# A change to a kernel

A Trainium2 kernel in raw Bass. Each change is traced through the code before it is run; then its result is given, and at the end why.

## The inputs

From the reference program:

~~~python
D_MODEL = 1024
BATCH = 1
SEQ = 256
DEPTH = 1
HEAD_DIM = D_MODEL // 8
DN_HEADS = 4
DN_DK = HEAD_DIM
DN_DV = HEAD_DIM
DN_CONV = 4
DN_CHUNK = 64
FOX_HEADS = 4
FOX_HD = HEAD_DIM
FOX_BLOCK = 128
MOE_EXPERTS = 32
MOE_TOPK = 4
MOE_FF = D_MODEL
MOE_BLOCK = 128
SWIGLU_LIMIT = 7.0
SWIGLU_ALPHA = 1.702
N_MOD = 6
RMS_EPS = 1e-6
L2_EPS = 1e-6
DN_QKV = DN_HEADS * (2 * DN_DK + DN_DV)
DN_W = DN_HEADS * DN_DV
FOX_W = FOX_HEADS * FOX_HD
IN_SIZES = (DN_QKV, DN_W, DN_HEADS, DN_HEADS, 3 * FOX_W, FOX_HEADS, D_MODEL, D_MODEL)
N_IN = sum(IN_SIZES)
kernel_name = "hybrid_deltanet_fox_moe_adaln"
_drawn_inputs = setup_inputs
def setup_inputs(seed: int = 0) -> dict:
    key = jax.random.key(seed)
    ks = jax.random.split(key, 24)
    f32 = jnp.float32
    nrm = jax.random.normal
    x = nrm(ks[0], (BATCH, SEQ, D_MODEL), f32)
    c = nrm(ks[1], (BATCH, D_MODEL), f32)
    w_ada = nrm(ks[2], (DEPTH, D_MODEL, N_MOD * D_MODEL), f32) * (0.5 * D_MODEL ** -0.5)
    b_ada = 0.02 * nrm(ks[3], (DEPTH, N_MOD * D_MODEL), f32)
    g_norm1 = 1.0 + 0.02 * nrm(ks[4], (DEPTH, D_MODEL), f32)
    w_in = nrm(ks[5], (DEPTH, D_MODEL, N_IN), f32) * D_MODEL ** -0.5
    conv_w = nrm(ks[6], (DEPTH, DN_CONV, DN_QKV), f32) * DN_CONV ** -0.5
    a_log = jnp.log(jax.random.uniform(ks[7], (DEPTH, DN_HEADS), f32, 1.0, 16.0))
    dt = jnp.exp(jax.random.uniform(ks[8], (DEPTH, DN_HEADS), f32, math.log(1e-3), math.log(1e-1)))
    dt_bias = jnp.log(jnp.expm1(dt))
    g_onorm = 1.0 + 0.02 * nrm(ks[9], (DEPTH, DN_DV), f32)
    b_fgate = jax.random.uniform(ks[10], (DEPTH, FOX_HEADS), f32, 1.0, 4.0)
    w_o_delta = nrm(ks[11], (DEPTH, DN_W, D_MODEL), f32) * DN_W ** -0.5
    w_o_fox = nrm(ks[12], (DEPTH, FOX_W, D_MODEL), f32) * FOX_W ** -0.5
    w_out = nrm(ks[13], (DEPTH, D_MODEL, D_MODEL), f32) * D_MODEL ** -0.5
    g_norm2 = 1.0 + 0.02 * nrm(ks[14], (DEPTH, D_MODEL), f32)
    w_router = nrm(ks[15], (DEPTH, D_MODEL, MOE_EXPERTS), f32) * D_MODEL ** -0.5
    b_router = 0.01 * nrm(ks[16], (DEPTH, MOE_EXPERTS), f32)
    w_gate_up = nrm(ks[17], (DEPTH, MOE_EXPERTS, D_MODEL, 2 * MOE_FF), f32) * D_MODEL ** -0.5
    b_gate_up = 0.01 * nrm(ks[18], (DEPTH, MOE_EXPERTS, 2 * MOE_FF), f32)
    w_down = nrm(ks[19], (DEPTH, MOE_EXPERTS, MOE_FF, D_MODEL), f32) * MOE_FF ** -0.5
    b_down = 0.01 * nrm(ks[20], (DEPTH, MOE_EXPERTS, D_MODEL), f32)
    g_final = 1.0 + 0.02 * nrm(ks[21], (D_MODEL,), f32)
    return {"x": x, "c": c, "w_ada": w_ada, "b_ada": b_ada, "g_norm1": g_norm1, "w_in": w_in,
            "conv_w": conv_w, "a_log": a_log, "dt_bias": dt_bias, "g_onorm": g_onorm, "b_fgate": b_fgate,
            "w_o_delta": w_o_delta, "w_o_fox": w_o_fox, "w_out": w_out, "g_norm2": g_norm2,
            "w_router": w_router, "b_router": b_router, "w_gate_up": w_gate_up, "b_gate_up": b_gate_up,
            "w_down": w_down, "b_down": b_down, "g_final": g_final}
def setup_inputs(seed=0):
    import zlib
    import numpy as np
    out = dict(_drawn_inputs(seed))
    spreads = {}
    factors = {'g_norm1': 2.874,
     'g_onorm': 4.882,
     'b_gate_up': 55.644,
     'b_down': 64.0,
     'g_final': 7.412,
     'g_norm2': 6.842,
     'b_router': 7.585}
    for name, (base, spread) in spreads.items():
        noise = np.random.default_rng([zlib.crc32(name.encode()), seed]).standard_normal(out[name].shape)
        drawn = base * np.exp(spread * noise) if base else spread * noise
        out[name] = __import__('jax').numpy.asarray(drawn.astype(out[name].dtype))
    for name, factor in factors.items():
        out[name] = (out[name] * factor).astype(out[name].dtype)
    return out
~~~

## The kernel

This version passes the check below. Parts that the changes do not touch are left out, as marked.

~~~python
from contextlib import ExitStack
import concourse.bass as bass
from concourse import mybir
F32 = mybir.dt.float32
U32 = mybir.dt.uint32
ALU = mybir.AluOpType
ACT = mybir.ActivationFunctionType
AX = mybir.AxisListType
P = 128
BIG = 1e30
def mask_columns():
    kept = [("ident", P), ("iota_slot", 64), ("iota_expert", 32), ("rms_eps", 1), ("ones", P), ("before", P)]
# ... lines 13 to 23 left out
def layer_kernel(nc, x, c, w_ada, b_ada, g_norm1, w_in, conv_w, a_log, dt_bias, g_onorm, b_fgate,
                 w_o_delta, w_o_fox, w_out, g_norm2, w_router, b_router, w_gate_up, b_gate_up,
                 w_down, b_down, g_final, kept_masks, early_masks, out):
    T, D = x.shape[1], x.shape[2]
    KD = D // P
    TT = T // P
    HD = g_onorm.shape[1]
    H = a_log.shape[1]
    CH = 64
# ... lines 33 to 38 left out
    SCALE = float(HD) ** -0.5
# ... lines 40 to 42 left out
    NSTREAM = 8
    LEVELS = 6
# ... lines 45 to 52 left out
    with ExitStack() as ctx:
# ... lines 54 to 56 left out
        ps = ctx.enter_context(nc.psum_tensor("ps", [P, 8, 512], F32))
        sems = {}
        def S(name):
            if name not in sems:
                sems[name] = ctx.enter_context(nc.semaphore(name))
            return sems[name]
# ... lines 63 to 82 left out
        mod = keep(o + 128, 48)
# ... lines 84 to 91 left out
        merged = keep(4096, 2048).rearrange("p (k n) -> p k n", k=KD)
# ... lines 93 to 97 left out
        fox_p0 = keep(0, 512).rearrange("p (h n) -> p h n", h=H)
        fox_p1 = keep(512, 1024).rearrange("p (h n) -> p h n", h=H)
        fox_e0 = keep(2048, 512).rearrange("p (h n) -> p h n", h=H)
        fox_e1 = keep(2560, 1024).rearrange("p (h n) -> p h n", h=H)
        fox_pt0 = keep(2048, 1024).rearrange("p (h n) -> p h n", h=H)
        fox_pt1 = keep(3072, 512).rearrange("p (h n) -> p h n", h=H)
        gates = arena(0, 4096).rearrange("p (m n) -> p m n", n=T)
# ... lines 105 to 108 left out
        qn, kn, vT = qkv[:, 0:4, :], qkv[:, 4:8, :], qkv[:, 8:12, :]
        fqk = arena(11300, 2048).rearrange("p (m n) -> p m n", n=T)
        fv = arena(13348, 1024).rearrange("p (t n) -> p t n", t=TT)
# ... lines 112 to 116 left out
        attn_t = arena(21412, 1024).rearrange("p (t h n) -> p t h n", t=TT, h=H)
# ... lines 118 to 121 left out
        Xm = arena(16292, 1024).rearrange("p (t h n) -> p t h n", t=TT, h=H)
# ... lines 123 to 125 left out
        u_sb = dec_l
        w_t = dec_a
        state = Lm[:, 0]
        vnew = Mm
        o_sb = Rm
        exg = keep(o + 1193, 1024).rearrange("p (h n) -> p h n", h=H)
        oaT = arena(12324, 1024).rearrange("p (h n) -> p h n", h=H)
        obT = arena(11300, 1024).rearrange("p (h n) -> p h n", h=H)
# ... lines 134 to 139 left out
        ident = km("ident")
# ... lines 141 to 153 left out
        eg = sm(16).rearrange("p (h n) -> p h n", h=H)
        A1, A2 = sm(8), sm(8)
        fmax, fsum = sm(8).rearrange("p (t h) -> p t h", t=TT), sm(8).rearrange("p (t h) -> p t h", t=TT)
# ... lines 157 to 173 left out
        def vec(name, i=0, n=1):
            return vecs[:, BCVEC[name] + i:BCVEC[name] + i + n]
# ... lines 176 to 182 left out
        def wait_past_first(eng, sem, count):
            if not (isinstance(count, int) and count == 0):
                eng.wait_ge(sem, count)
        def bank(b, a=0, n=512):
            return ps[:, b, a:a + n]
# ... lines 188 to 191 left out
            return win3[:, :, col:col + 256], ("p (k n) -> p k n", dict(k=KD))
        def rows_unit(w, r0, kk):
            return (w[0, r0:r0 + kk * P, :].rearrange("(k p) n -> p k n", p=P), ("p (k n) -> p k n", dict(k=kk)))
        UNITS = [("ada0", k, ada_unit(0, k)) for k in range(KD)]
        UNITS += [("dn", u, win_unit(256 * u)) for u in range(6)]
        UNITS += [("fqk", u, win_unit(COL_FOX + 256 * u)) for u in range(4)]
        UNITS += [("fv", u, win_unit(COL_FOX + 2 * W + 256 * u)) for u in range(2)]
        UNITS += [("z", u, win_unit(COL_Z + 256 * u)) for u in range(2)]
# ... lines 200 to 207 stand in the diff
        def unit_sb(n):
            return ring[:, n % NSTREAM, :]
        def unit_arrived(pe, name, i):
            n = UNIT_AT[(name, i)]
            pe.wait_ge(S(f"slot_in{n % NSTREAM}"), 16 * (n // NSTREAM + 1))
            return unit_sb(n)
        STREAMED = [16 * len(range(k, NUNITS, NSTREAM)) for k in range(NSTREAM)] + [0] * 12
        def expert_chunk_sem(u):
# ... lines 216 to 218 left out
        def _(sp):
            def stream(n):
                _, _, (src, view) = UNITS[n]
                if n >= NSTREAM:
                    sp.wait_ge(S("unit_used"), n - NSTREAM + 1)
# ... lines 224 to 226 left out
                sp.dma_start(dst, src).then_inc(S(f"slot_in{n % NSTREAM}"), 16)
            stream(0)
            sp.dma_start(masks_kept, kept_masks).then_inc(S("small_in"), 16)
            sp.dma_start(vrows[0:8, :], c[0].rearrange("(k p) -> k p", p=P)).then_inc(S("small_in"), 16)
            sp.dma_start(vrows[8:56, :], b_ada[0].rearrange("(k p) -> k p", p=P)).then_inc(S("small_in"), 16)
            sp.dma_start(vrows[56:64, :], g_norm1[0].rearrange("(k p) -> k p", p=P)).then_inc(S("small_in"), 16)
            sp.dma_start(vrows[64:72, :], g_norm2[0].rearrange("(k p) -> k p", p=P)).then_inc(S("small_in"), 16)
            sp.dma_start(vrows[72:120, :], conv_w[0].rearrange("j (k p) -> (j k) p", p=P)).then_inc(S("small_in"), 16)
            sp.dma_start(vrows[120:121, :], g_onorm).then_inc(S("small_in"), 16)
            sp.dma_start(xtok, x[0].rearrange("(t p) d -> p t d", p=P)).then_inc(S("x_in"), 16)
            for n in range(1, NUNITS):
                stream(n)
            def load_gu(e, par, k):
                sp.dma_start(ring[:, par * KD + k, :], w_gate_up[0, e, k * P:(k + 1) * P, :]).then_inc(
                    expert_chunk_sem(par * KD + k), 16)
            def load_dn(e, j):
                sp.dma_start(ring[:, 16 + j, :].rearrange("p (k n) -> p k n", k=2),
                             w_down[0, e, j * 256:(j + 1) * 256, :].rearrange("(k p) n -> p k n", p=P)).then_inc(
                    expert_chunk_sem(16 + j), 16)
# ... lines 246 to 254 stand in the diff
                load_gu(1, 1, k)
            sp.wait_ge(S("out_ps"), 4)
            for k in (2, 3, 4, 5):
                load_gu(0, 0, k)
            for k in range(4, KD):
                load_gu(1, 1, k)
            def next_gu(I, i, par, ks=range(KD)):
                for k in ks:
                    sp.wait_ge(S("gu_used"), I * 16 + (par * KD - 16 + k + 1))
                    load_gu(i * 2 + par, par, k)
            def next_dn(I, i, par):
                for j in range(4):
                    sp.wait_ge(S("dn_used"), I * 8 + (par * 4 - 4 + j + 1))
# ... lines 268 to 289 left out
            sp.wait_ge(S("gu_used"), n * (16 * PAIRS) + (16 * PAIRS - 8))
            sp.dma_start(flat[:, 0:1024], g_final.partition_broadcast(P)).then_inc(S("gfin_in"), 16)
        @block.tensor
        def _(pe):
            def mm(dst, lhsT, rhs, start, stop):
                return pe.matmul(dst, lhsT, rhs, start=start, stop=stop, skip_group_check=True)
            pe.wait_ge(S("small_in"), 112)
            pe.transpose(bank(7, 0, 121), vrows[0:121, :], ident[0:121, 0:121]).then_inc(S("vecs_t"), 1)
# ... lines 298 to 303 left out
            def ada(part, b, ks=range(KD)):
                for k in ks:
                    w = unit_arrived(pe, f"ada{part}", k)
                    for q in range(4):
                        last = mm(ps[32 * q:32 * q + 32, b, :], cb[:, k, :], w[:, 512 * q:512 * q + 512],
                                  k == 0, k == KD - 1)
                    last.then_inc(S("unit_used"), 1)
            def mod_transposes(part, b):
                pe.wait_ge(S("mod_rows_sb"), part + 1)
                for s in range(4):
                    last = pe.transpose(bank(b, s * P, P), mod_rows[:, s * P:(s + 1) * P], ident)
                last.then_inc(S("mod_cols_ps"), 1)
            pe.wait_ge(S("cb_ready"), 1)
            ada(0, 4, range(5))
            pe.wait_ge(S("xsq_ready"), 1)
            for k in range(KD):
                last = mm(bank(5, 0, T), km("ones"), tmp.rearrange("p (k n) -> p k n", k=KD)[:, k, :],
                          k == 0, k == KD - 1)
            last.then_inc(S("xss_ps"), 1)
            ada(0, 4, range(5, KD))
# ... lines 324 to 344 stand in the diff
            for k in range(KD):
                last = mm(ps[0:12, 2, 0:T], wsmall[:, k, :], hT[:, k, :], k == 0, k == KD - 1)
            last.then_inc(S("small_ps"), 1)
            project("fqk", 0)
            pe.wait_ge(S("small_t_ready"), 1)
            for t in range(TT):
                last = pe.transpose(bank(2, 256 + 12 * t, 12), small_t[0:12, t * P:(t + 1) * P], ident[0:12, 0:12])
            last.then_inc(S("small_ps"), 1)
            project("fqk", 1)
# ... lines 354 to 405 left out
            for t in range(TT):
                for h in range(H):
                    last = mm(bank(3 + t, h * P, P), kn[:, h, t * P:(t + 1) * P], qn[:, h, t * P:(t + 1) * P],
# ... lines 409 to 411 left out
            ada(1, 5)
            mod_transposes(1, 6)
            pe.wait_ge(S("X1_ready"), 1)
            for t in range(TT):
                for h in range(H):
                    last = pe.transpose(bank((2, 7)[t], h * P, P), Xm[:, t, h, :], ident)
            last.then_inc(S("U1_ps"), 1)
            project("gates", 0)
            pe.wait_ge(S("mod_cols_taken"), 2)
            pe.wait_ge(S("attn_ready"), 1)
# ... lines 422 to 443 stand in the diff
            last.then_inc(S("uw_ps"), 1)
            for t in range(TT):
# ... lines 446 to 516 stand in the diff
                for m in (2 * g, 2 * g + 1):
                    for k in range(KD):
                        last = mm(bank((5, 6, 7, 4)[g], (m % 2) * T, T), wo[k // 2][:, k % 2, m * P:(m + 1) * P],
                                  merged[:, k, :], k == 0, k == KD - 1)
                last.then_inc(S("out_ps"), 1)
            for k in range(KD):
                if k % 2 == 0:
                    pe.wait_ge(S("xsq_ready"), k // 2 + 2)
                last = mm(bank(5, 0, T), km("ones"), x1sq[:, k, :], k == 0, k == KD - 1)
            last.then_inc(S("xss_ps"), 1)
            pe.wait_ge(S("gt2b_ready"), 1)
            for k in range(KD):
                last = mm(bank(6 + k // 4, (k % 4) * P, P), gt2b[:, k, :], ident, True, True)
# ... lines 530 to 663 left out
        def _(act):
            chain = [0]
            def link(ins):
                chain[0] += 1
                ins.then_inc(S("act_chain"), 1)
                act.wait_ge(S("act_chain"), chain[0])
# ... lines 670 to 684 left out
            A(rstd, rstd, ACT.Exp, scale=-0.5).then_inc(S("rstd_ready"), 1)
# ... lines 686 to 689 left out
            nproj = [0]
            def take(name, u):
                n = nproj[0]
                nproj[0] += 1
                act.wait_ge(S("unit_used"), UNIT_AT[(name, u)] + 1)
                src = bank(n % 2).rearrange("p (m n) -> p m n", m=2)
                f = {"z": ACT.Silu, "gates": ACT.Sigmoid}.get(name, ACT.Copy)
                if name == "fv":
                    dst = fv[:, :, 256 * u:256 * u + 256]
                elif name == "dn":
                    dst = raw[:, 2 * u:2 * u + 2, 3:RAW]
                else:
                    dst = {"fqk": fqk, "z": zT, "gates": gates}[name][:, 2 * u:2 * u + 2, :]
                A(dst, src, f).then_inc(S("proj_taken"), 1)
# ... lines 704 to 709 left out
            A(small_t[0:12, :], ps[0:12, 2, 0:T], ACT.Copy).then_inc(S("small_t_ready"), 1)
# ... lines 711 to 720 left out
            A(e8, ab8, ACT.Exp, scale=-1.0).then_inc(S("e8_ready"), 1)
# ... lines 722 to 732 left out
            A(eg, exg[:, :, CH - 1:T:CH], ACT.Copy).then_inc(S("exg_ready"), 1)
            for half in range(2):
# ... lines 735 to 737 left out
                A(dst[:, 512:1024], bank(7), ACT.Ln, bias=km("rms_eps")).then_inc(S("qk_ss_taken"), 1)
                act.wait_ge(S("qk_ss_taken"), half + 1)
                A(dst, dst, ACT.Exp, scale=-0.5).then_inc(S("qk_rstd"), 1)
                take("fv", half)
            act.wait_ge(S("cums_taken"), 1)
            link(A(bx, cums[:, 0, :, 0:H], ACT.Exp))
            A(kdf, cums[:, 1, :, 0:H], ACT.Exp).then_inc(S("bx_ready"), 1)
            act.wait_ge(S("dec_ready"), 1)
            A(dec_l, dec_l, ACT.Exp, scale=-1.0)
            A(dec_a, dec_a, ACT.Exp).then_inc(S("decay_ready"), 1)
            take("z", 0)
            take("z", 1)
            take("gates", 0)
            for s in range(1, LEVELS):
# ... lines 752 to 780 stand in the diff
                    last = A(u_sb[:, t, h, :], bank(3 + t, h * P, P), ACT.Square,
                             accum_out=oss[:, t, h:h + 1])
            link(last)
            link(A(oss, oss, ACT.Ln, scale=1.0 / HD, bias=km("rms_eps")))
            A(oss, oss, ACT.Exp, scale=-0.5).then_inc(S("oss_ready"), 1)
            for g in range(4):
                act.wait_ge(S("x1_ready"), g + 1)
                A(x1sq[:, 2 * g:2 * g + 2, :], xT[:, 2 * g:2 * g + 2, :], ACT.Square).then_inc(S("xsq_ready"), 1)
            act.wait_ge(S("xss_ps"), 2)
            link(A(rs2, bank(5, 0, T), ACT.Ln, scale=1.0 / D, bias=km("rms_eps")))
            A(rs2, rs2, ACT.Exp, scale=-0.5).then_inc(S("rstd_ready"), 1)
            act.wait_ge(S("h2_scaled"), 1)
            for k in range(4):
                last = A(merged[:, k, :], merged[:, k, :], ACT.Identity, scale=A2[:, k:k + 1],
                         bias=mod[:, 24 + k:25 + k])
            last.then_inc(S("h2T_low"), 1)
            act.wait_ge(S("gt2_ps"), 1)
            A(gt2_row.rearrange("p (b n) -> p b n", b=2), ps[:, 6:8, :], ACT.Copy).then_inc(S("gt2_taken"), 1)
            act.wait_ge(S("logits_ps"), 1)
            A(small_t[0:E, :], ps[0:E, 5, 0:T], ACT.Copy).then_inc(S("logits_t_ready"), 1)
            for t in range(TT):
                act.wait_ge(S("h2tok_ps"), t + 1)
                A(h2tok[:, t, :].rearrange("p (b n) -> p b n", b=2), ps[:, 6:8, :], ACT.Copy).then_inc(
                    S("h2tok_taken"), 1)
            act.wait_ge(S("top_ready"), 1)
            for t in range(TT):
                last = A(top8[:, t, 0:TOPK], top8[:, t, 0:TOPK], ACT.Exp, bias=ssum[:, t:t + 1],
                         accum_out=ssum[:, 2 + t:3 + t])
            last.then_inc(S("top_exp"), 1)
            def take_xg(n):
                act.wait_ge(S("xg_ps"), n)
                A(xg[:, 0:4, :], bank(7).rearrange("p (k n) -> p k n", k=4), ACT.Copy).then_inc(S("xg_ready"), 1)
            def expert(i, par, more):
# ... lines 814 to 819 left out
                A(act_t, bank(7), ACT.Copy).then_inc(S("act_t_ready"), 1)
# ... lines 821 to 833 left out
            for t in range(TT):
# ... lines 835 to 838 left out
                link(A(x2sq[:, t, :].rearrange("p (b n) -> p b n", b=2), ps[:, 2 * t:2 * t + 2, :], ACT.Square,
                       accum_out=oss[:, 0, t:t + 1]))
                A(oss[:, 1, t:t + 1], oss[:, 0, t:t + 1], ACT.Sqrt, scale=1.0 / D, bias=km("rms_eps")).then_inc(
# ... lines 842 to 847 left out
        def _(dve):
            chain = [0]
            def link(ins):
                chain[0] += 1
                ins.then_inc(S("dve_chain"), 1)
                dve.wait_ge(S("dve_chain"), chain[0])
            TTn, TS, STT, CP = dve.tensor_tensor, dve.tensor_scalar, dve.scalar_tensor_tensor, dve.tensor_copy
# ... lines 855 to 857 left out
            CP(cb, vecs[:, 0:KD].unsqueeze(2).to_broadcast([P, KD, 32])).then_inc(S("cb_ready"), 1)
            dve.wait_ge(S("x_t"), 2)
            CP(xTf[:, 0:1024].rearrange("p (b n) -> p b n", b=2), ps[:, 0:2, :]).then_inc(S("xT_half"), 1)
# ... lines 861 to 864 left out
            def take_mod(part, b):
                dve.wait_ge(S("mod_cols_ps"), part + 1)
                m = mod[:, 16 * part:16 * part + 16].rearrange("p (i s) -> p i s", i=4)
                src = bank(b).rearrange("p (s i r) -> p i s r", s=4, i=4)[:, :, :, 0]
                bb = vec("b_ada", 16 * part, 16).rearrange("p (i s) -> p i s", i=4)
                ins = TTn(m, src, bb, ALU.add)
                ins.then_inc(S("mod_cols_taken"), 1)
                dve.wait_ge(S("mod_cols_taken"), part + 1)
            def take_mod_rows(part, b):
                dve.wait_ge(S("unit_used"), UNIT_AT[(f"ada{part}", KD - 1)] + 1)
                CP(mod_rows, bank(b)).then_inc(S("mod_rows_sb"), 1)
            take_mod_rows(0, 4)
            take_mod(0, 6)
            ins = STT(A1, mod[:, 8:16], 1.0, vec("g1", 0, KD), ALU.add, ALU.mult)
            ins.then_inc(S("A1_ready"), 1)
# ... lines 880 to 884 left out
            for u in range(6):
                dve.wait_ge(S("proj_taken"), u + 1)
# ... lines 887 to 898 left out
            ins = CP(s12, bank(2, 256, 24).rearrange("p (t c) -> p t c", t=TT))
            ins.then_inc(S("s12_ready"), 1)
# ... lines 901 to 905 left out
            STT(ab8, y8, -1.0, y8, ALU.mult, ALU.max).then_inc(S("y8_ready"), 1)
            dve.wait_ge(S("e8_ready"), 1)
            ins = TS(u8, e8, 1.0, None, ALU.add)
            ins.then_inc(S("u8_ready"), 1)
# ... lines 910 to 917 left out
            ins = TS(g8[:, :, 4:8], y8[:, :, 4:8], -1.0, None, ALU.mult)
            ins.then_inc(S("g8_ready"), 1)
            dve.wait_ge(S("g8_ready"), 1)
            CP(gb, g8.unsqueeze(3).to_broadcast([P, TT, 2 * H, P])).then_inc(S("gb_ready"), 1)
            dve.wait_ge(S("cums_ps"), 1)
            ins = CP(cums.rearrange("p a t h -> p (a t h)"), bank(2, 288, 48))
            ins.then_inc(S("cums_taken"), 1)
            dve.wait_ge(S("cums_taken"), 1)
            for half in range(2):
# ... lines 927 to 929 left out
                if half == 0:
                    STT(v, v, SCALE, r, ALU.mult, ALU.mult).then_inc(S("unit_qk"), 1)
                else:
                    TTn(v, v, r, ALU.mult).then_inc(S("unit_qk"), 1)
# ... lines 934 to 974 left out
            def level(s):
                for t in range(TT):
                    last = TTn(Mm[:, t], Lm[:, t], em(f"level{s}").unsqueeze(1).to_broadcast([P, H, P]), ALU.mult)
                return last
            link(level(0))
            for t in range(TT):
                last = TTn(Xm[:, t], ident.unsqueeze(1).to_broadcast([P, H, P]), Mm[:, t], ALU.subtract)
            last.then_inc(S("X1_ready"), 1)
            dve.wait_ge(S("X1_ready"), 1)
            level(1).then_inc(S("M_ready"), 1)
            dve.wait_ge(S("pairs_ps"), 2)
            for t in range(TT):
                last = TTn(attn_t[:, t], bank(3 + t).rearrange("p (h n) -> p h n", h=H), dec_a[:, t], ALU.mult)
            last.then_inc(S("attn_ready"), 1)
            TTn(qn, qn, exg, ALU.mult).then_inc(S("qd_ready"), 1)
            take_mod_rows(1, 5)
            take_mod(1, 6)
            dve.wait_ge(S("U1_ps"), 1)
# ... lines 993 to 1064 stand in the diff
                    last = STT(xT[:, m, :], bank((5, 6, 7, 4)[g], (m % 2) * T, T), mod[:, 16 + m:17 + m],
                               xT[:, m, :], ALU.mult, ALU.add)
                last.then_inc(S("x1_ready"), 1)
            dve.wait_ge(S("x1_ready"), 4)
            dve.wait_ge(S("rstd_ready"), 2)
            for half in range(2):
                ks = slice(4 * half, 4 * half + 4)
                ins = TTn(merged[:, ks, :], xT[:, ks, :], rs2.unsqueeze(1).to_broadcast([P, 4, T]), ALU.mult)
                ins.then_inc(S("h2_scaled"), 1)
            dve.wait_ge(S("h2_scaled"), 2)
            for k in range(4, KD):
                last = TS(merged[:, k, :], merged[:, k, :], A2[:, k:k + 1], mod[:, 24 + k:25 + k], ALU.mult, ALU.add)
# ... lines 1077 to 1084 left out
            TS(ssum[:, 0:2], top8[:, :, 0], -1.0, None, ALU.mult).then_inc(S("top_ready"), 1)
# ... lines 1086 to 1099 left out
            CP(counts, bank(4, 64, E)).then_inc(S("slots_taken"), 1)
            def weigh_choices():
# ... lines 1102 to 1105 left out
                for j in range(TOPK):
# ... lines 1107 to 1110 left out
                    ins = TTn(gate_w, gate_w, part, ALU.add)
                    if j == TOPK - 1:
                        ins.then_inc(S("gate_w_ready"), 1)
# ... lines 1114 to 1121 left out
                CP(rounds_u, rounds_f).then_inc(S("rounds_ready"), 1)
                dve.wait_ge(S("route_ps"), 2)
                CP(scat[0:E, :], ps[0:E, 7, 0:T]).then_inc(S("gates_t_ready"), 1)
                dve.wait_ge(S("gt2_taken"), 1)
                dve.wait_ge(S("bdown_in"), 16)
                TTn(ypair, ypair, gt2_row, ALU.mult).then_inc(S("bdown_ready"), 1)
# ... lines 1128 to 1138 left out
            def select(e, par):
                rows = ident.rearrange("p (q e) -> p q e", q=4)[:, :, bass.ds(e, 1)]
                return CP(sel[:, par], rows.to_broadcast([P, 4, SLOTS]))
            def take_xg(n):
                dve.wait_ge(S("xg_ps"), n)
                CP(xg[:, 4:8, :], bank(6).rearrange("p (k n) -> p k n", k=4)).then_inc(S("xg_ready"), 1)
            def expert(I, i, par, more):
# ... lines 1146 to 1148 left out
                TS(gate_a, bank(4), LIMIT, None, ALU.min).then_inc(S("gate_ready"), 1)
                TS(up_a, bank(5), LIMIT, -LIMIT, ALU.min, ALU.max).then_inc(S("up_ready"), 1)
                dve.wait_ge(S("gate_ready"), e + 1)
                dve.wait_ge(S("up_ready"), e + 1)
                STT(up_a, up_a, 1.0, gate_a, ALU.add, ALU.mult).then_inc(S("up_done"), 1)
                dve.wait_ge(S("up_done"), e + 1)
                dve.wait_ge(S("sig_ready"), e + 1)
                TTn(gate_a, up_a, sig_a, ALU.mult).then_inc(S("act_ready"), 1)
# ... lines 1157 to 1169 left out
                if par == 0:
                    dve.wait_ge(S("scat_ps"), I + 1)
                    CP(scat, bank(7, 0, T)).then_inc(S("scat_ready"), 1)
# ... lines 1173 to 1193 left out
            def later_round(q):
                dve.wait_ge(S("scattered"), q * PAIRS)
                TS(posm, posm, -float(SLOTS), None, ALU.add).then_inc(S("posm_moved"), 1)
# ... lines 1197 to 1260 left out
~~~

## The check

Each version is built for the chip and then run in the instruction-level simulator with its race detector on. The run must end, and the outputs must be finite and agree with the reference within bounds. A version can fail by a data race, a semaphore race, a deadlock, NaN or inf, wrong values, a read of memory that it has not written, or a refusal by the build. The simulator fills memory that was never written with NaN and refuses most reads of bytes that still belong to an earlier tile.

## Change 1, to the kernel above

~~~diff
--- before.py
+++ after.py
@@ -200,8 +200,8 @@
         UNITS += [("ada1", k, ada_unit(1, k)) for k in range(KD)]
         UNITS += [("gates", u, win_unit(COL_GATES + 256 * u)) for u in range(8)]
         UNITS += [("ada2", k, ada_unit(2, k)) for k in range(KD)]
+        UNITS += [("wo_fox", u, rows_unit(w_o_fox, 256 * u, 2)) for u in range(2)]
         UNITS += [("wo_delta", u, rows_unit(w_o_delta, 256 * u, 2)) for u in range(2)]
-        UNITS += [("wo_fox", u, rows_unit(w_o_fox, 256 * u, 2)) for u in range(2)]
         UNITS += [("w_out", u, rows_unit(w_out, 256 * u, 2)) for u in range(4)]
         NUNITS = len(UNITS)
         UNIT_AT = {(name, i): n for n, (name, i, _) in enumerate(UNITS)}
@@ -246,9 +246,12 @@
             sp.wait_ge(S("oT_ps"), 1)
             for j in range(4):
                 load_dn(0, j)
-            assert UNIT_AT[("wo_delta", 0)] % NSTREAM == 6 and NUNITS % NSTREAM == 6
-            sp.wait_ge(S("y_ps"), 8)
-            for k in (6, 7, 0, 1):
+            assert UNIT_AT[("wo_fox", 0)] % NSTREAM == 6 and NUNITS % NSTREAM == 6
+            sp.wait_ge(S("yb_ps"), 4)
+            for k in (6, 7):
+                load_gu(0, 0, k)
+            sp.wait_ge(S("ya_ps"), 4)
+            for k in (0, 1):
                 load_gu(0, 0, k)
             sp.wait_ge(S("merged_ready"), 4)
             for k in range(4):
@@ -324,21 +327,22 @@
             mod_transposes(0, 6)
             pe.wait_ge(S("hT_ready"), 2)
             nproj = [0]
-            def project(name, u):
+            def project(name, u, ms=(0, 1)):
                 n = nproj[0]
-                nproj[0] += 1
                 b = n % 2
                 w = unit_arrived(pe, name, u).rearrange("p (k n) -> p k n", k=KD)
-                if n >= 2:
+                if ms[0] == 0 and n >= 2:
                     pe.wait_ge(S("proj_taken"), n - 1)
-                for m in range(2):
+                for m in ms:
                     for k in range(KD):
                         if name == "fv":
                             lhsT, rhs = hT[:, k, m * P:(m + 1) * P], w[:, k, :]
                         else:
                             lhsT, rhs = w[:, k, m * P:(m + 1) * P], hT[:, k, :]
                         last = mm(bank(b, m * T, T), lhsT, rhs, k == 0, k == KD - 1)
-                last.then_inc(S("unit_used"), 1)
+                if ms[-1] == 1:
+                    last.then_inc(S("unit_used"), 1)
+                    nproj[0] += 1
             for u in range(6):
                 project("dn", u)
             pe.wait_ge(S("narrow_in"), 112)
@@ -422,22 +426,48 @@
             for s in range(1, LEVELS):
                 pe.wait_ge(S("U_ready"), s)
                 pe.wait_ge(S("M_ready"), s)
+                if s in (2, 3):
+                    pe.wait_ge(S("fox_s_taken"), s - 1)
+                if s == 5:
+                    pe.wait_ge(S("fox_pt_ready"), 1)
                 for t in range(TT):
                     for h in range(H):
                         last = mm(bank((2, 7)[t], h * P, P), Mm[:, t, h, :], Um[:, t, h, :], True, True)
                 last.then_inc(S("R_ps"), 1)
-                project("gates", s)
+                project("gates", s, (0,))
                 pe.wait_ge(S("R_ready"), s)
+                if s > 1:
+                    pe.wait_ge(S("X_ready"), s - 1)
                 for t in range(TT):
                     for h in range(H):
                         last = mm(bank(5 + t, h * P, P), Xm[:, t, h, :], Rm[:, t, h, :], True, True)
+                last.then_inc(S("XR_ps"), 1)
                 if s < LEVELS - 1:
                     for t in range(TT):
                         for h in range(H):
                             last = mm(bank(3 + t, h * P, P), Rm[:, t, h, :], Xm[:, t, h, :], True, True)
-                last.then_inc(S("XMX_ps"), 1)
-            project("gates", LEVELS)
+                    last.then_inc(S("RX_ps"), 1)
+                if s == 1:
+                    for h in range(H):
+                        last = mm(bank((2, 7)[h // 2], (h % 2) * T, T), fqk[:, h, P:T], fqk[:, H + h, :], True, True)
+                    last.then_inc(S("fox_ps"), 1)
+                if s == 2:
+                    for h in range(H):
+                        last = mm(bank(2, h * P, P), fqk[:, h, 0:P], fqk[:, H + h, 0:P], True, True)
+                    last.then_inc(S("fox_ps"), 1)
+                if s == 4:
+                    pe.wait_ge(S("fox_p_ready"), 1)
+                    for h in range(H):
+                        pe.transpose(bank((2, 7)[h // 2], (h % 2) * T, P), fox_p0[:, h, :], ident)
+                        last = pe.transpose(bank((2, 7)[h // 2], (h % 2) * T + P, P), fox_p1[:, h, 0:P], ident)
+                    last.then_inc(S("fox_ps"), 1)
+                if s == 5:
+                    for h in range(H):
+                        last = pe.transpose(bank(2, h * P, P), fox_p1[:, h, P:T], ident)
+                    last.then_inc(S("fox_ps"), 1)
+                project("gates", s, (1,))
             pe.wait_ge(S("U_ready"), LEVELS)
+            pe.wait_ge(S("fox_pt_ready"), 2)
             for t in range(TT):
                 for h in range(H):
                     last = mm(bank((2, 7)[t], h * P, P), Um[:, t, h, :], vb[:, t, h, :], True, True)
@@ -446,71 +476,73 @@
                 for h in range(H):
                     last = mm(bank(3 + t, h * P, P), kbx[:, t, h, :], Um[:, t, h, :], True, True)
             last.then_inc(S("uw_ps"), 1)
-            project("gates", LEVELS + 1)
-            pe.wait_ge(S("proj_taken"), nproj[0])
             for h in range(H):
-                q, k = fqk[:, h, :], fqk[:, H + h, :]
-                mm(bank(5, h * P, P), q[:, 0:P], k[:, 0:P], True, True)
-                last = mm(bank((6, 0)[h // 2], (h % 2) * T, T), q[:, P:T], k, True, True)
+                b = 5 + h // 2
+                mm(bank(b, (h % 2) * T, T), fv[:, 0, h * P:(h + 1) * P], fox_pt0[:, h, :], True, False)
+                last = mm(bank(b, (h % 2) * T + P, P), fv[:, 1, h * P:(h + 1) * P], fox_pt1[:, h, :], False, True)
             last.then_inc(S("fox_ps"), 1)
             pe.wait_ge(S("uw_taken"), 1)
             pe.wait_ge(S("uw_taken"), 2)
             pe.wait_ge(S("qd_ready"), 1)
+            between_state = {1: lambda: project("gates", LEVELS, (1,)), 2: lambda: project("gates", LEVELS + 1, (1,)),
+                             3: lambda: ada(2, 6, range(3, 6))}
+            between_vnew = {0: lambda: project("gates", LEVELS, (0,)), 1: lambda: project("gates", LEVELS + 1, (0,)),
+                            2: lambda: ada(2, 6, range(3)), 3: lambda: ada(2, 6, range(6, KD))}
             for n in range(NCH):
                 t, r = n // 2, (n % 2) * CH
                 rows = slice(r, r + CH)
                 toks = slice(n * CH, (n + 1) * CH)
-                pe.wait_ge(S("state_ready"), n + 1)
-                for h in range(H):
-                    last = mm(ps[rows, 2, h * P:(h + 1) * P], w_t[:, t, h, rows], state[:, h, :], True, True)
-                last.then_inc(S("ws_ps"), 1)
-                for h in range(H):
-                    mm(ps[rows, 3 + t, h * P:(h + 1) * P], qn[:, h, toks], state[:, h, :], h == 0, False)
+                if n > 0:
+                    pe.wait_ge(S("state_ready"), n)
+                    for h in range(H):
+                        last = mm(ps[rows, 2, h * P:(h + 1) * P], w_t[:, t, h, rows], state[:, h, :], True, True)
+                    last.then_inc(S("ws_ps"), 1)
+                    for h in range(H):
+                        mm(ps[rows, 3 + t, h * P:(h + 1) * P], qn[:, h, toks], state[:, h, :], h == 0, False)
+                    between_state[n]()
                 pe.wait_ge(S("vnew_ready"), n + 1)
                 if n < NCH - 1:
                     for h in range(H):
                         last = mm(bank(7, h * P, P), kd[rows, t, h, :], vnew[rows, t, h, :], True, True)
                     last.then_inc(S("ds_ps"), 1)
-                if n % 2:
+                if n == 0:
                     for h in range(H):
-                        last = mm(bank(3 + t, h * P, P), attn_t[:, t, h, :], vnew[:, t, h, :], False, True)
+                        mm(ps[rows, 3, h * P:(h + 1) * P], attn_t[rows, t, h, rows], vnew[rows, t, h, :], h == 0, True)
+                elif n % 2:
+                    cols = rows if n == 1 else slice(0, P)
+                    for h in range(H):
+                        last = mm(ps[cols, 3 + t, h * P:(h + 1) * P], attn_t[:, t, h, cols], vnew[:, t, h, :],
+                                  False, True)
                     last.then_inc(S("o_ps"), 1)
-                if n == 0:
-                    pe.wait_ge(S("fox_p_ready"), 1)
+                if n == 2:
+                    pe.wait_ge(S("obT_ready"), 1)
+                between_vnew[n]()
+            wf = [unit_arrived(pe, "wo_fox", u).rearrange("p (k n) -> p k n", k=2) for u in range(2)]
+            def out_branch(w, o, b, g, sem):
+                for m in (2 * g, 2 * g + 1):
+                    for k in range(H):
+                        last = mm(bank(b, (m % 2) * T, T), w[k // 2][:, k % 2, m * P:(m + 1) * P], o[:, k, :],
+                                  k == 0, k == H - 1)
+                last.then_inc(S(sem), 1)
+            pe.wait_ge(S("proj_taken"), nproj[0])
+            for g in range(4):
+                if g >= 2:
+                    pe.wait_ge(S("yb_taken"), g - 1)
+                out_branch(wf, obT, g % 2, g, "yb_ps")
+                if g == 0:
+                    mod_transposes(2, 6)
+                if g == 1:
+                    pe.wait_ge(S("on_ready"), 1)
                     for h in range(H):
-                        pe.transpose(bank((6, 0)[h // 2], (h % 2) * T, P), fox_p0[:, h, :], ident)
-                        pe.transpose(bank((6, 0)[h // 2], (h % 2) * T + P, P), fox_p1[:, h, 0:P], ident)
-                        last = pe.transpose(bank(5, h * P, P), fox_p1[:, h, P:T], ident)
-                    last.then_inc(S("fox_ps"), 1)
-                if n == 1:
-                    pe.wait_ge(S("fox_pt_ready"), 2)
-                    for h in range(H):
-                        b = (1, 5)[h // 2]
-                        mm(bank(b, (h % 2) * T, T), fv[:, 0, h * P:(h + 1) * P], fox_pt0[:, h, :], True, False)
-                        last = mm(bank(b, (h % 2) * T + P, P), fv[:, 1, h * P:(h + 1) * P], fox_pt1[:, h, :],
-                                  False, True)
-                    last.then_inc(S("fox_ps"), 1)
-            pe.wait_ge(S("on_ready"), 1)
-            for h in range(H):
-                for t in range(TT):
-                    last = pe.transpose(bank((2, 7)[h // 2], (h % 2) * T + t * P, P), o_sb[:, t, h, :], ident)
-            last.then_inc(S("oT_ps"), 1)
-            ada(2, 6)
-            mod_transposes(2, 0)
-            pe.wait_ge(S("obT_ready"), 1)
+                        for t in range(TT):
+                            last = pe.transpose(bank((2, 7)[h // 2], (h % 2) * T + t * P, P), o_sb[:, t, h, :], ident)
+                    last.then_inc(S("oT_ps"), 1)
+            wd = [unit_arrived(pe, "wo_delta", u).rearrange("p (k n) -> p k n", k=2) for u in range(2)]
             pe.wait_ge(S("oaT_ready"), 1)
-            wd = [unit_arrived(pe, "wo_delta", u).rearrange("p (k n) -> p k n", k=2) for u in range(2)]
-            wf = [unit_arrived(pe, "wo_fox", u).rearrange("p (k n) -> p k n", k=2) for u in range(2)]
             for g in range(4):
-                for br, (w, o) in enumerate(((wd, oaT), (wf, obT))):
-                    b = ((1, 2), (3, 4))[g % 2][br]
-                    if g >= 2:
-                        pe.wait_ge(S("y_taken"), 2 * (g - 2) + br + 1)
-                    for m in (2 * g, 2 * g + 1):
-                        for k in range(H):
-                            last = mm(bank(b, (m % 2) * T, T), w[k // 2][:, k % 2, m * P:(m + 1) * P], o[:, k, :],
-                                      k == 0, k == H - 1)
-                    last.then_inc(S("y_ps"), 1)
+                if g >= 2:
+                    pe.wait_ge(S("ya_taken"), g - 1)
+                out_branch(wd, oaT, 3 + g % 2, g, "ya_ps")
             wo = [unit_arrived(pe, "w_out", u).rearrange("p (k n) -> p k n", k=2) for u in range(4)]
             pe.wait_ge(S("merged_ready"), 4)
             for g in range(4):
@@ -752,29 +784,31 @@
                 act.wait_ge(S("R_ps"), s)
                 A(Rm[:, 0], bank(2).rearrange("p (h n) -> p h n", h=H), ACT.Copy)
                 A(Rm[:, 1], bank(7).rearrange("p (h n) -> p h n", h=H), ACT.Copy).then_inc(S("R_ready"), 1)
+                if s == 3:
+                    act.wait_ge(S("fox_max_ready"), 1)
+                    for t in range(TT):
+                        for h in range(H):
+                            p = (fox_p0, fox_p1)[t][:, h, :]
+                            last = A(p, p, ACT.Exp, bias=fmax[:, t, h:h + 1], accum_out=fsum[:, t, h:h + 1])
+                    last.then_inc(S("fox_exp"), 1)
+                if s == 4:
+                    act.wait_ge(S("fox_ps"), 3)
+                    A(fox_pt0[:, 0:2, :], ps[:, 2, :].rearrange("p (h n) -> p h n", h=2), ACT.Copy)
+                    A(fox_pt0[:, 2:4, :], ps[:, 7, :].rearrange("p (h n) -> p h n", h=2), ACT.Copy).then_inc(
+                        S("fox_pt_ready"), 1)
+                if s == 5:
+                    act.wait_ge(S("fox_ps"), 4)
+                    A(fox_pt1, bank(2).rearrange("p (h n) -> p h n", h=H), ACT.Copy).then_inc(S("fox_pt_ready"), 1)
                 take("gates", s)
-            take("gates", LEVELS)
             act.wait_ge(S("uw_ps"), 1)
-            A(u_sb[:, 0], bank(2).rearrange("p (h n) -> p h n", h=H), ACT.Copy)
+            A(u_sb[CH:P, 0], ps[CH:P, 2, :].rearrange("p (h n) -> p h n", h=H), ACT.Copy)
             A(u_sb[:, 1], bank(7).rearrange("p (h n) -> p h n", h=H), ACT.Copy).then_inc(S("uw_taken"), 1)
             act.wait_ge(S("uw_ps"), 2)
             A(w_t, ps[:, 3:5, :].rearrange("p t (h n) -> p t h n", h=H), ACT.Copy).then_inc(S("uw_taken"), 1)
+            act.wait_ge(S("fox_ps"), 5)
+            A(obT, ps[:, 5:7, :].rearrange("p b (h n) -> p (b h) n", h=2), ACT.Copy).then_inc(S("obT_ready"), 1)
+            take("gates", LEVELS)
             take("gates", LEVELS + 1)
-            for t in range(TT):
-                act.wait_ge(S("fox_max_ready"), t + 1)
-                for h in range(H):
-                    p = (fox_p0, fox_p1)[t][:, h, :]
-                    last = A(p, p, ACT.Exp, bias=fmax[:, t, h:h + 1], accum_out=fsum[:, t, h:h + 1])
-                last.then_inc(S("fox_exp"), 1)
-            act.wait_ge(S("fox_ps"), 2)
-            act.wait_ge(S("fox_s_taken"), 1)
-            A(fox_pt0[:, 0:2, :], ps[:, 6, :].rearrange("p (h n) -> p h n", h=2), ACT.Copy)
-            A(fox_pt0[:, 2:4, :], ps[:, 0, :].rearrange("p (h n) -> p h n", h=2), ACT.Copy).then_inc(
-                S("fox_pt_ready"), 1)
-            A(fox_pt1, bank(5).rearrange("p (h n) -> p h n", h=H), ACT.Copy).then_inc(S("fox_pt_ready"), 1)
-            act.wait_ge(S("fox_ps"), 3)
-            A(obT[:, 0:2, :], ps[:, 1, :].rearrange("p (h n) -> p h n", h=2), ACT.Copy)
-            A(obT[:, 2:4, :], ps[:, 5, :].rearrange("p (h n) -> p h n", h=2), ACT.Copy).then_inc(S("obT_ready"), 1)
             for t in range(TT):
                 act.wait_ge(S("o_ps"), t + 1)
                 for h in range(H):
@@ -993,72 +1027,89 @@
             CP(Um[:, 0], bank(2).rearrange("p (h n) -> p h n", h=H))
             CP(Um[:, 1], bank(7).rearrange("p (h n) -> p h n", h=H)).then_inc(S("U_ready"), 1)
             for s in range(1, LEVELS):
-                dve.wait_ge(S("XMX_ps"), s)
                 if s < LEVELS - 1:
-                    TTn(Xm, Xm, ps[:, 3:5, :].rearrange("p t (h n) -> p t h n", h=H), ALU.subtract)
+                    dve.wait_ge(S("R_ps"), s)
+                    level(s + 1).then_inc(S("M_ready"), 1)
+                dve.wait_ge(S("XR_ps"), s)
                 TTn(Um, Um, ps[:, 5:7, :].rearrange("p t (h n) -> p t h n", h=H), ALU.subtract).then_inc(
                     S("U_ready"), 1)
+                if s < LEVELS - 1:
+                    dve.wait_ge(S("RX_ps"), s)
+                    TTn(Xm, Xm, ps[:, 3:5, :].rearrange("p t (h n) -> p t h n", h=H), ALU.subtract).then_inc(
+                        S("X_ready"), 1)
+                    dve.wait_ge(S("X_ready"), s)
                 dve.wait_ge(S("U_ready"), s + 1)
-                if s < LEVELS - 1:
-                    level(s + 1).then_inc(S("M_ready"), 1)
+                if s == 1:
+                    dve.wait_ge(S("fox_ps"), 1)
+                    for j, b in enumerate((2, 7)):
+                        last = STT(fox_p1[:, 2 * j:2 * j + 2, :], bank(b).rearrange("p (h n) -> p h n", h=2), SCALE,
+                                   fox_e1[:, 2 * j:2 * j + 2, :], ALU.mult, ALU.subtract)
+                    last.then_inc(S("fox_s_taken"), 1)
+                if s == 2:
+                    dve.wait_ge(S("fox_ps"), 2)
+                    STT(fox_p0, bank(2).rearrange("p (h n) -> p h n", h=H), SCALE, fox_e0, ALU.mult,
+                        ALU.subtract).then_inc(S("fox_s_taken"), 1)
+                    dve.wait_ge(S("fox_s_taken"), 2)
+                    dve.tensor_reduce(fmax[:, 0, :], fox_p0, AX.X, ALU.max)
+                    link(dve.tensor_reduce(fmax[:, 1, :], fox_p1, AX.X, ALU.max))
+                    TS(fmax, fmax, -1.0, None, ALU.mult).then_inc(S("fox_max_ready"), 1)
+                if s == 3:
+                    dve.wait_ge(S("fox_exp"), 1)
+                    link(dve.reciprocal(fsum, fsum))
+                    TTn(fox_p0, fox_p0, fsum[:, 0, :].unsqueeze(2).to_broadcast([P, H, P]), ALU.mult)
+                    TTn(fox_p1, fox_p1, fsum[:, 1, :].unsqueeze(2).to_broadcast([P, H, T]), ALU.mult).then_inc(
+                        S("fox_p_ready"), 1)
             dve.wait_ge(S("M_ready"), LEVELS - 1)
-            dve.memset(state, 0.0).then_inc(S("state_ready"), 1)
-            dve.wait_ge(S("fox_ps"), 1)
-            STT(fox_p0, bank(5).rearrange("p (h n) -> p h n", h=H), SCALE, fox_e0, ALU.mult, ALU.subtract)
-            for j, b in enumerate((6, 0)):
-                last = STT(fox_p1[:, 2 * j:2 * j + 2, :], bank(b).rearrange("p (h n) -> p h n", h=2), SCALE,
-                           fox_e1[:, 2 * j:2 * j + 2, :], ALU.mult, ALU.subtract)
-            last.then_inc(S("fox_s_taken"), 1)
-            dve.wait_ge(S("fox_s_taken"), 1)
-            dve.tensor_reduce(fmax[:, 0, :], fox_p0, AX.X, ALU.max)
-            link(dve.tensor_reduce(fmax[:, 1, :], fox_p1, AX.X, ALU.max))
-            TS(fmax, fmax, -1.0, None, ALU.mult).then_inc(S("fox_max_ready"), 2)
+            dve.wait_ge(S("uw_ps"), 1)
+            CP(vnew[0:CH, 0], ps[0:CH, 2, :].rearrange("p (h n) -> p h n", h=H)).then_inc(S("vnew_ready"), 1)
             dve.wait_ge(S("uw_taken"), 1)
             for n in range(NCH):
                 t, r = n // 2, (n % 2) * CH
                 rows = slice(r, r + CH)
-                dve.wait_ge(S("ws_ps"), n + 1)
-                TTn(vnew[rows, t], u_sb[rows, t], ps[rows, 2, :].rearrange("p (h n) -> p h n", h=H),
-                    ALU.subtract).then_inc(S("vnew_ready"), 1)
+                if n > 0:
+                    dve.wait_ge(S("ws_ps"), n)
+                    TTn(vnew[rows, t], u_sb[rows, t], ps[rows, 2, :].rearrange("p (h n) -> p h n", h=H),
+                        ALU.subtract).then_inc(S("vnew_ready"), 1)
                 if n < NCH - 1:
                     dve.wait_ge(S("ds_ps"), n + 1)
-                    for h in range(H):
-                        last = STT(state[:, h, :], state[:, h, :], eg[:, h, n:n + 1], bank(7, h * P, P),
-                                   ALU.mult, ALU.add)
+                    if n == 0:
+                        last = CP(state, bank(7).rearrange("p (h n) -> p h n", h=H))
+                    else:
+                        for h in range(H):
+                            last = STT(state[:, h, :], state[:, h, :], eg[:, h, n:n + 1], bank(7, h * P, P),
+                                       ALU.mult, ALU.add)
                     last.then_inc(S("state_ready"), 1)
-                    dve.wait_ge(S("state_ready"), n + 2)
-                if n == 0:
-                    dve.wait_ge(S("fox_exp"), 2)
-                    link(dve.reciprocal(fsum, fsum))
-                    TTn(fox_p0, fox_p0, fsum[:, 0, :].unsqueeze(2).to_broadcast([P, H, P]), ALU.mult)
-                    TTn(fox_p1, fox_p1, fsum[:, 1, :].unsqueeze(2).to_broadcast([P, H, T]), ALU.mult).then_inc(
-                        S("fox_p_ready"), 1)
+                    dve.wait_ge(S("state_ready"), n + 1)
+            take_mod_rows(2, 6)
+            def take_yb(g):
+                dve.wait_ge(S("yb_ps"), g + 1)
+                gb_ms = gates[:, 8 + 2 * g:10 + 2 * g, :]
+                TTn(gb_ms, bank(g % 2).rearrange("p (m n) -> p m n", m=2), gb_ms, ALU.mult).then_inc(S("yb_taken"), 1)
+            take_yb(0)
+            take_mod(2, 6)
+            link(STT(A2, mod[:, 32:40], 1.0, vec("g2", 0, KD), ALU.add, ALU.mult))
             dve.wait_ge(S("oss_ready"), 1)
             for t in range(TT):
                 last = per_head(o_sb[:, t], 3 + t, oss[:, t, :])
             last.then_inc(S("on_ready"), 1)
+            take_yb(1)
             dve.wait_ge(S("oT_ps"), 1)
             for j, b in enumerate((2, 7)):
                 last = STT(oaT[:, 2 * j:2 * j + 2, :], bank(b).rearrange("p (h n) -> p h n", h=2), vec("go"),
                            zT[:, 2 * j:2 * j + 2, :], ALU.mult, ALU.mult)
             last.then_inc(S("oaT_ready"), 1)
-            take_mod_rows(2, 6)
-            take_mod(2, 0)
-            link(STT(A2, mod[:, 32:40], 1.0, vec("g2", 0, KD), ALU.add, ALU.mult))
-            dve.wait_ge(S("obT_ready"), 1)
+            take_yb(2)
+            take_yb(3)
             CP(gt2b, mod[:, 40:48].unsqueeze(2).to_broadcast([P, KD, P])).then_inc(S("gt2b_ready"), 1)
             for g in range(4):
-                ba, bb = ((1, 2), (3, 4))[g % 2]
                 ms = slice(2 * g, 2 * g + 2)
-                dve.wait_ge(S("y_ps"), 2 * g + 1)
-                TTn(merged[:, ms, :], bank(ba).rearrange("p (m n) -> p m n", m=2), gates[:, ms, :],
-                    ALU.mult).then_inc(S("y_taken"), 1)
-                dve.wait_ge(S("y_ps"), 2 * g + 2)
-                gb_ms = gates[:, 8 + 2 * g:10 + 2 * g, :]
-                ins = TTn(gb_ms, bank(bb).rearrange("p (m n) -> p m n", m=2), gb_ms, ALU.mult)
-                ins.then_inc(S("y_taken"), 1)
-                dve.wait_ge(S("y_taken"), 2 * g + 2)
-                TTn(merged[:, ms, :], merged[:, ms, :], gb_ms, ALU.add).then_inc(S("merged_ready"), 1)
+                dve.wait_ge(S("ya_ps"), g + 1)
+                TTn(merged[:, ms, :], bank(3 + g % 2).rearrange("p (m n) -> p m n", m=2), gates[:, ms, :],
+                    ALU.mult).then_inc(S("ya_taken"), 1)
+                dve.wait_ge(S("yb_taken"), g + 1)
+                dve.wait_ge(S("ya_taken"), g + 1)
+                TTn(merged[:, ms, :], merged[:, ms, :], gates[:, 8 + 2 * g:10 + 2 * g, :], ALU.add).then_inc(
+                    S("merged_ready"), 1)
             for g in range(4):
                 dve.wait_ge(S("out_ps"), g + 1)
                 for m in (2 * g, 2 * g + 1):
~~~

### Trace

**Step 1. The hunks.**
- UNITS: the `wo_fox` units now come before the `wo_delta` units.
- SP: slots 6, 7 reload after `yb_ps` 4, slots 0, 1 after `ya_ps` 4; `y_ps` goes.
- `project`: may run one `m` half; `unit_used` and `nproj` move only with half 1.
- PE level loop: `XMX_ps` splits into `XR_ps` (banks 5, 6) and `RX_ps` (banks 3, 4); `X_ready` is new; Fox scores and transposes enter banks 2, 7.
- PE tail: Fox output in banks 5, 6; the chunk loop skips the zero state at n=0; ada2 goes into the chunk loop, still in bank 6; branch outputs use banks 0, 1 and 3, 4.
- ACT: Fox exp and copies move into s=3, 4, 5; `u_sb[CH:P, 0]` only; `obT` earlier.
- DVE: level masking earlier, Fox work in s=1, 2, 3, `vnew` chunk 0 by copy, `state` by copy, split y loops.

**Step 2. Unit numbering.** 8+6+4+2+2 = 22, ada1 to 30, gates to 38, ada2 to 46. `wo_fox` is 46, 47 (slots 6, 7), `wo_delta` 48, 49 (slots 0, 1), `w_out` 50 to 53 (slots 2 to 5); NUNITS 54, 54 % 8 = 6. Both assertion terms hold. The last stream waits for `unit_used` 53-8+1 = 46, reached by ada2 k=7. Slots 6, 7 are last read before `yb_ps` 4, slots 0, 1 before `ya_ps` 4.

**Step 3. Split projections.** Does the double-call keep bank and count? Half 0 uses n without moving it, waits `proj_taken` n-1; half 1 uses the same n, increments. Gates 6: half 0 in `between_vnew[0]`, half 1 in `between_state[1]`. Gates 7: `between_vnew[1]`, `between_state[2]`. Then ada2 k 0-2, 3-5, 6-7. So `unit_used` still rises in unit order. Half 1's start clears bits of a finished half 0 only, whose data stays.

**Step 4. Level loop, first trip.** PE needs `U_ready` 1, `M_ready` 1, writes banks 2, 7, `R_ps` 1. DVE waits `R_ps` 1, then `level(2)` overwrites Mm, which PE has finished reading. ACT copies to Rm. PE waits `R_ready` 1, writes 5, 6 (`mod_cols_taken` 2 released them), then 3, 4 (`attn_ready`). DVE updates Um after `XR_ps`; PE's Um reads ended at `R_ps`. Xm is written only after `RX_ps` 1, past both Xm readers. Fox scores overwrite banks 2, 7 after `R_ready` 1, so ACT's reads are over. fqk was taken at indices 6 to 9, fv at 10, 11; gates 1 is index 15 and waits `proj_taken` 14.

**Step 5. Middle trips.** s=2: PE waits `fox_s_taken` 1 before rewriting 2, 7, and `X_ready` 1 before reading Xm or rewriting 3, 4. `fox_ps` 2 in bank 2. s=3 waits `fox_s_taken` 2. DVE links the reductions and raises `fox_max_ready` 1; ACT at s=3 exponentiates, `fox_exp` 1; DVE at s=3 normalises, `fox_p_ready` 1. PE at s=4 waits for that and transposes into 2, 7 after `R_ready` 4. Is there a cycle? ACT at s=3 has already given `R_ready` 3, and PE's s=3 needs nothing from the exp; ACT then takes gates 3, reaches s=4 and gives `R_ready` 4 before waiting `fox_ps` 3. No cycle.

**Step 6. Last trip.** s=5: `fox_pt_ready` 1 frees 2, 7; `X_ready` 4 is the last. RX is not issued and no one waits for a fifth. `fox_ps` 4 in bank 2, ACT copies, PE waits `fox_pt_ready` 2 before the u product. `M_ready` is 1+4 = 5 = LEVELS-1. `U_ready` 6 frees banks 5, 6 for the Fox output.

**Step 7. Fox storage.** pt0 covers keep 2048-3071, pt1 3072-3583, the same bytes as e0 and e1. Is pt written under a read of e? e is last read at DVE s=2; pt waits `fox_ps` 3, behind `fox_p_ready`. obT lies on fqk's first half, written after `fox_ps` 5. But fox_p0 and fox_p1 (keep 0-1535) are now written during the levels and while gates projections still read hT. The lines placing hT and the early level masks are left out, so an alias there cannot be tested; no printed line shows one.

**Step 8. Chunk 0.** After `uw_ps` 1, DVE reads bank 2 partitions 0-63 while ACT may read 64-127 of the same bank. The PSUM page of the Trainium skill puts collisions at bank × 32-partition quadrant, and these are quadrants 0, 1 against 2, 3; ACT's bank 7 is separate. vnew lies on Mm, whose last reader preceded `uw_ps`. With zero state, vnew = u and the next state = ds, so both copies are exact. state lies on Lm; its last mask read is `level(5)` on DVE, before `M_ready` 5.

**Step 9. Output accumulation.** n=0: `attn_t[rows, t, h, rows]`, [64, 64], into bank 3 partitions 0-63, start on h=0; the other heads find cleared bits and overwrite. n=1: the state product starts on quadrants 2, 3 only, then K=128 attention accumulates there, `cols = rows`. The zero region follows written quadrants, so chunk 0 survives. The former full product used both chunks together, so cross-chunk terms must already be zero. n=3 uses all 128 columns over bank 4, both halves seeded at n=2, 3. `o_ps` reaches 2.

**Step 10. Chunk counters.** `state_ready` 1, 2, 3 against PE waits n = 1, 2, 3; `ws_ps` 1, 2, 3 against DVE waits n; `vnew_ready` 1 to 4. `ds_ps` 1 to 3. Bank 7 is rewritten only after the `state_ready` wait. `u_sb` rows 0-63 of t=0 are not written but DVE reads only rows 64-127 there at n=1.

**Step 11. Bank 6 and obT.** PE waits `obT_ready` 1 at n=2 before ada2 starts in bank 6. ACT reaches obT after `fox_ps` 5, before taking gates 6, so it does not depend on n=2. Nothing else writes bank 6 until `mod_transposes(2, 6)`, which waits `mod_rows_sb` 3.

**Step 12. Branches.** PE waits all `proj_taken`, then yb g=0 in bank 0. DVE: mod rows, take_yb(0), take_mod, on, take_yb(1). PE: g=0, transposes, g=1 in bank 1, wait `on_ready`, oT, then g=2 needs `yb_taken` 1, g=3 needs 2. Each wait is met by an earlier DVE item. Banks 2, 7 are free by `vnew_ready` 4 and `state_ready` 3. ya uses 3, 4 after `oaT_ready`, behind DVE's last per-head read. gt2b follows `yb_ps` 4, which stands behind PE's `obT_ready` wait at n=2. The out banks 5, 6, 7, 4 are free by `merged_ready` 4.

**Step 13. Weighing.** No fault is found in the printed lines. The riskiest new access is the shared bank 2 read at chunk 0, closed by the row split `ps[CH:P, 2, :]` against `ps[0:CH, 2, :]`; beside it stands the earlier write of fox_p at keep 0, whose possible aliases are unseen. The forecast is a pass.

Verdict before the run: it passes the check (chance of passing: 77 in 100).

### Result

The version passed the check.

## Why change 1 passed

A near version failed with a data race:

~~~text
PsumBankConflict: PSUM bank conflict (core 0): Activation READ(ps) and the earlier DVE READ(ps) both use PSUM bank 2, partitions 0-31, and nothing orders them: the earlier instruction is DVE instruction #154 and engine Activation is only synchronized with DVE instructions through #153.
Prior Instruction I-3850 : DVE TensorCopy wait:S[uw_ps]>=1 out=[dt.float32@ring_set+22528:[[40960, 64], [1, 512]]] in=[dt.float32@ps_set+1024:[[4096, 64], [1, 512]]]  update:S[vnew_ready]++1
Current Instruction I-3387 : ACT Activation wait:S[uw_ps]>=1 out=[dt.float32@ring_set+38820:[[40960, 128], [1, 512]]] in=[dt.float32@ps_set+1024:[[4096, 128], [1, 512]], 0, 1, 0] func=ActivationFunctionType.Copy 
~~~

From that version to this one:

~~~diff
--- before.py
+++ after.py
@@ -802,5 +802,5 @@
                 take("gates", s)
             act.wait_ge(S("uw_ps"), 1)
-            A(u_sb[:, 0], bank(2).rearrange("p (h n) -> p h n", h=H), ACT.Copy)
+            A(u_sb[CH:P, 0], ps[CH:P, 2, :].rearrange("p (h n) -> p h n", h=H), ACT.Copy)
             A(u_sb[:, 1], bank(7).rearrange("p (h n) -> p h n", h=H), ACT.Copy).then_inc(S("uw_taken"), 1)
             act.wait_ge(S("uw_ps"), 2)
~~~

The place that the near version broke is chunk 0. Both readers of PSUM bank 2 are released by `uw_ps` >= 1: DVE's `CP(vnew[0:CH, 0], ps[0:CH, 2, :]...)` and ACT's copy into `u_sb`. Nothing orders one against the other, because `uw_taken` is waited for by DVE only after its copy.

The line that keeps it right is `A(u_sb[CH:P, 0], ps[CH:P, 2, :]...)`. With CH = 64, ACT reads partitions 64-127 (quadrants 2, 3) and DVE reads 0-63 (quadrants 0, 1).

The near version had ACT read `bank(2)` whole. Its message names that pair: I-3850, DVE TensorCopy over 64 partitions, and I-3387, ACT Activation over 128, both in bank 2, "partitions 0-31", unordered.

The message shows that the checker reports unordered reads in a shared quadrant. The PSUM page gives the rule per bank and 32-partition quadrant, reads against reads included, and measured different quadrants of one bank as clean. This kernel on a chip is not run.

The narrower copy loses nothing: the first `vnew` rows come straight from PSUM, and the only later subtraction from `u_sb` at t=0 is at n=1, rows 64-127.

The trace in hindsight. The forecast was right. Step 8 decided it, naming bank 2 and both row ranges; step 13 ranked it riskiest. One step has false words: step 10, "u_sb rows 0-63 of t=0 are not written". Only the PSUM copy skips them; `u_sb = dec_l` had `A(dec_l, dec_l, ACT.Exp, scale=-1.0)`, and the later Square writes all 128 rows. Its conclusion stands. Step 7 left the placing of hT open, and step 9 inferred that the dropped cross-chunk block is zero; the pass settles both for this simulator and these inputs. The trace did not test `oT_ps` as the release of `load_dn`; in PE's program it now stands after ada2 and the first two `wo_fox` products, and the simulator reported no race there.

To carry over. When a change lets a second engine read a PSUM result that another engine already copies after the same semaphore, check that the two reads are ordered or share no bank and 32-partition quadrant, though both only read.
